# A change to a kernel

A Trainium2 kernel in raw Bass. Each change is traced through the code before it is run; then its result is given, and at the end why.

## The inputs

From the reference program:

~~~python
D_MODEL = 1024
BATCH = 1
SEQ = 256
DEPTH = 2
MEM_LEN = 256
N_EVEN = (DEPTH + 1) // 2
N_ODD = DEPTH // 2
D_FF = 2816
NORM_EPS = 1e-6
ATTN_BLOCK = 128
RET_HEADS = 4
RET_DK = 128
RET_DV = 128
RET_CHUNK = 128
RET_ROPE_BASE = 10000.0
SSM_HEADS = 8
SSM_HEAD_DIM = 64
SSM_D_INNER = SSM_HEADS * SSM_HEAD_DIM
SSM_D_STATE = 64
SSM_GROUPS = 2
SSM_CONV = 4
SSM_CHUNK = 128
SSM_CONV_DIM = SSM_D_INNER + 2 * SSM_GROUPS * SSM_D_STATE
EVEN_SPLITS = (RET_HEADS * RET_DK, RET_HEADS * RET_DK, RET_HEADS * RET_DV, RET_HEADS * RET_DV, SSM_D_INNER, SSM_CONV_DIM, SSM_HEADS)
EVEN_IN = sum(EVEN_SPLITS)
EVEN_MIX = RET_HEADS * RET_DV + SSM_D_INNER
NSA_HEADS = 8
NSA_KV_HEADS = 2
NSA_HEAD_DIM = 64
NSA_CMP_BLOCK = 32
NSA_CMP_STRIDE = 16
NSA_CMP_HIDDEN = 256
NSA_SEL_BLOCK = 64
NSA_TOPN = 16
NSA_WINDOW = 512
NSA_SEL_QBLOCK = 64
NSA_FORCE_SCORE = 1e6
SWA_HEADS = 8
SWA_KV_HEADS = 2
SWA_HEAD_DIM = 64
SWA_WINDOW = 128
ODD_IN = sum(ODD_SPLITS)
XATTN_HEADS = 4
~~~

The reference program's inputs, by name, type and shape:

~~~text
x: float32 [1, 256, 1024]
mem: float32 [1, 256, 1024]
norm_w: float32 [2, 4, 1024]
final_norm_w: float32 [1024]
mem_norm_w: float32 [1024]
ffn_w_gate: float32 [2, 2, 1024, 2816]
ffn_w_up: float32 [2, 2, 1024, 2816]
ffn_w_down: float32 [2, 2, 2816, 1024]
xattn_wq: float32 [2, 1024, 1024]
xattn_wkv: float32 [2, 1024, 2048]
xattn_wo: float32 [2, 1024, 1024]
even_w_in: float32 [1, 1024, 3336]
even_w_out: float32 [1, 1024, 1024]
ssm_conv_w: float32 [1, 4, 768]
ssm_conv_b: float32 [1, 768]
ssm_dt_bias: float32 [1, 8]
ssm_a_log: float32 [1, 8]
ssm_d: float32 [1, 8]
ssm_norm_w: float32 [1, 512]
odd_w_in: float32 [1, 1024, 2072]
odd_w_out: float32 [1, 1024, 1024]
nsa_cmp_pe: float32 [1, 2, 32, 64]
nsa_cmp_w1: float32 [1, 2, 2048, 256]
nsa_cmp_w2: float32 [1, 2, 256, 64]
swa_sinks: float32 [1, 8]
~~~

## The kernel

This version passes the check below. Parts that the changes do not touch are left out, as marked.

~~~python
from contextlib import ExitStack
import numpy as np
import concourse.bass as bass
from concourse import mybir
F32 = mybir.dt.float32
F32R = mybir.dt.float32r
BF16 = mybir.dt.bfloat16
ALU = mybir.AluOpType
ACT = mybir.ActivationFunctionType
AX = mybir.AxisListType
P = 128
SEQ, MEM, D = 256, 256, 1024
TT = SEQ // P
KT = D // P
DFF = 2816
CW = 256
FJ = DFF // CW
CHUNK = KT * CW
EPS = 1e-6
# ... lines 20 to 22 left out
RET_H, DK = 4, 128
SSM_H, HP, NS, SSM_IN = 8, 64, 64, 512
CONV_CH, CONV_W = 768, 4
XT = CONV_CH // P
# ... lines 27 to 41 left out
def shape_constants():
# ... lines 43 to 58 left out
    scale = DK ** -0.5
# ... lines 60 to 89 left out
    for layer in range(2):
# ... lines 91 to 114 left out
def build(nc, d, out):
    at, n_chunks = chunk_plan()
    ctx = ExitStack()
    with ctx:
        def sb(name, shape, dt=F32):
            return ctx.enter_context(nc.sbuf_tensor(name, shape, dt))
        def sem(name):
            return ctx.enter_context(nc.semaphore(name))
        ps = ctx.enter_context(nc.psum_tensor("ps", [P, 8, 512], F32))
        x = sb("x", [P, TT, D])
        xn = sb("xn", [P, TT, D])
        hT = sb("hT", [P, KT, 2, SEQ], F32R)
        hT_hi, hT_lo = hT[:, :, 0, :], hT[:, :, 1, :]
        memT_hi = sb("memT_hi", [P, KT, MEM], F32R)
        memT_lo = sb("memT_lo", [P, KT, MEM], F32R)
        raw = sb("raw", [P, RING, CHUNK])
        w_hi = sb("w_hi", [P, RING, CHUNK], F32R)
        w_lo = sb("w_lo", [P, RING, CHUNK], F32R)
        xk = sb("xk", [P, KT, MEM])
        xv = sb("xv", [P, TT, D])
        consts = sb("consts", [P, CONST_W])
        masks_f = xk[:, 0:3, :].rearrange("p a b -> p (a b)")
        masks = sb("masks", [P, MASK_W], BF16)
        msum = sb("msum", [P, 4])
        msq = sb("msq", [P, 16])
        rstd = sb("rstd", [P, 2])
        neg_half = sb("neg_half", [P, 8])
        half_rstd = sb("half_rstd", [P, 2])
        norm_cols = sb("norm_cols", [P, 9 * KT])
        rstd_mem = sb("rstd_mem", [P, 2])
        first_keys = sb("first_keys", [P, 2, MEM])
        mem_row = sb("mem_row", [P, MEM])
        DT_AT, GATE_AT, SMALL_W = 0, KT * SSM_H, KT * SSM_H + KT * 3 * NH + 120
        small_w = xk[:, :, :].rearrange("p k c -> p (k c)")[:, 1024:1024 + SMALL_W]
        small_w_hi = sb("small_w_hi", [P, SMALL_W], F32R)
        small_w_lo = sb("small_w_lo", [P, SMALL_W], F32R)
# ... lines 151 to 187 left out
        chunks_used = sem("chunks_used")
        small_in = sem("small_in")
        x_in = [sem(f"x_in{t}") for t in range(TT)]
# ... lines 191 to 198 left out
        neg_half_set = sem("neg_half_set")
        sq_done = sem("sq_done")
# ... lines 201 to 205 left out
        x_added = sem("x_added")
        gate_copied, gate_read, gate_scaled = sem("gate_copied"), sem("gate_read"), sem("gate_scaled")
        norm_cols_in, xT_in, memT_in = sem("norm_cols_in"), [sem("xT_in0"), sem("xT_in1")], sem("memT_in")
# ... lines 209 to 222 left out
        act_step, dve_step, pool_step = sem("act_step"), sem("dve_step"), sem("pool_step")
        SETS = {("norm", 0, 1): 0, "mix0": 1, ("norm", 0, 2): 2, ("norm", 0, 3): 3, ("norm", 1, 0): 4,
                ("norm", 1, 1): 5, ("norm", 1, 2): 6, ("norm", 1, 3): 7}
        HALF_DONE = {0: 2, 4: 4, 5: 6, 6: 8, 8: 10}
        BLOCKS = [(0, 0), (0, 1), (1, 0), (1, 1)]
        def nth(v):
            return v - 1 if v else 0
        def norm_no(layer, i):
            return 1 + 4 * layer + i if layer or i else 0
        def keys(layer, i):
            return first_keys[:, :, :] if layer + i == 0 else xk[:, 2 * i:2 * i + 2, :]
        def kv_out(layer, i):
            return (k_read, 4 * layer + i + 1) if i < 4 else (v_read, 4 * layer + i - 3)
        def norm_col(v, k):
            c = (8 if v == 1 else nth(v)) * KT + k
            return norm_cols[:, c:c + 1]
        def w_view(ap):
            return ap.rearrange("(k p) c -> p k c", p=P)
        def pieces_of(name):
            kind = name[0]
            if kind == "even":
                s = name[1]
                col = {"q": 0, "k": 512, "v": 1024, "g": 1536, "z": 2048, "x": 2560}[s[0]] + CW * int(s[1])
# ... lines 246 to 254 left out
            if kind == "cmp":
                kv, half = name[1] // 2, name[1] % 2
# ... lines 257 to 283 left out
        rstd_row = part(6144, [SEQ])
        gu_hi, gu_lo, gu_hi_last, gu_lo_last = (
            arena_r[:, i * 512:(i + 1) * 512].rearrange("p (k c) -> p k c", k=2) for i in range(4))
        class Even:
            xpad = part(0, [XT, SEQ + 3])
# ... lines 289 to 323 left out
        ev = Even
# ... lines 325 to 333 left out
        es = even_sems
# ... lines 335 to 380 left out
        CS_FILL, UNIT_FILL = 3, [(4, 0), (4, 1), (5, 0), (5, 1), (6, 0), (6, 1)]
        OT_BASE = {"cross0": 0, "odd": 4, "cross1": 8}
        UNITS = [(0, 0), (1, 0), (0, 1), (1, 1), (2, 0), (2, 1)]
        PV_AFTER = [1, 3, 4, 5]
        PV_BANK = [7, 7, 7, 0]
# ... lines 386 to 409 left out
        def _(sp):
            def load(n, dst_view, src):
                if n >= RING:
                    sp.wait_ge(lo_done, n - RING + 1)
                sp.dma_start(dst_view, src).then_inc(raw_in[n % RING], 16)
            def named_chunks(first, last):
                for n in range(first, last):
                    if n >= RING:
                        sp.wait_ge(lo_done, n - RING + 1)
                    for (kind, arg), src in pieces_of(named[n]):
                        dst = slot_k(n, arg) if kind == "k" else slot_k(n, CW)[:, :, arg:arg + P]
                        sp.dma_start(dst, src).then_inc(raw_in[n % RING], 16)
            def ffn(layer, which, first=False):
# ... lines 423 to 426 left out
                if first:
                    for kh in range(2):
                        ks = slice(4 * kh, 4 * kh + 4)
                        sp.dma_start(turned_raw[:, ks, :], d["xT"][:, ks, :]).then_inc(xT_in[kh], 16)
                        sp.dma_start(slot_k(base, CW)[:, ks, :], gate[0][:, ks, :])\
                          .then_inc(raw_in[0] if kh else first_in, 16)
# ... lines 433 to 441 stand in the diff
                        if not (first and isinstance(j, int) and j == 0 and c == 0):
                            sp.wait_ge(lo_done, j * 3 + (n - RING + 1))
# ... lines 444 to 449 stand in the diff
                    sp.dma_start(mem_rows, d["mem"][0].rearrange("(t p) c -> p t c", p=P)).then_inc(mem_in, 16)
                    sp.wait_ge(start_done, KT)
                    sp.dma_start(turned_raw, d["memT"][:, :, :]).then_inc(memT_in, 16)
                    tables = small_loads()
                    for j in range(2, 6):
                        turn(j)
                        for dst, src in tables[3 * (j - 2):3 * (j - 1)]:
                            sp.dma_start(dst, src).then_inc(small_in, 16)
                    for j, (a, b) in ((6, (0, 4)), (7, (4, 7))):
                        turn(j)
                        with nc.allow_non_contiguous_dma(reason="a few KB of per-channel columns"):
                            for dst, src in strided_loads()[a:b]:
                                sp.dma_start(dst, src).then_inc(small_in, 16)
# ... lines 463 to 473 left out
            for t in range(TT):
                for h in range(2):
                    sp.wait_ge(xn_done, 2 * t + h + 1)
                    hs = slice(h * 512, (h + 1) * 512)
                    sp.dma_start(out[0, t * P:(t + 1) * P, hs], xn[:, t, hs]).then_inc(out_sent, 16)
            sp.wait_ge(out_sent, 2 * 16 * TT)
        @block.scalar
        def _(act):
            made, steps = [0], [0]
            def step(ins):
                steps[0] += 1
                ins.then_inc(act_step, 1)
                act.wait_ge(act_step, steps[0])
            def hi_upto(limit):
                for n in range(made[0], min(limit, n_chunks)):
                    act.wait_ge(raw_in[n % RING], landed(n))
                    if n >= RING:
                        act.wait_ge(chunks_used, n - RING + 1)
                    for hi, _, src in parts_of(n):
                        ins = nc.scalar.activation(hi, src, ACT.Copy)
                    ins.then_inc(hi_done, 1)
                    made[0] = n + 1
            def squares(v, src, ready, tiles=(0, 1)):
                for t in tiles:
                    for h in range(2):
                        ready(t, h)
                        squared = squares_out[:, t, h, :] if v < 2 else xn[:, t, h * 512:(h + 1) * 512]
                        nc.scalar.activation(squared, src[:, t, h * 512:(h + 1) * 512], ACT.Square,
                                             scale=D ** -0.5, accum_out=msum[:, 2 * t + h:2 * t + h + 1])\
                          .then_inc(sq_done, 1)
            def evac_hi(w, dst, tiles=(0, 1)):
                for t in tiles:
                    for kh in range(2):
                        act.wait_ge(transposed, 4 * w + 2 * t + kh + 1)
# ... lines 508 to 515 stand in the diff
                                             ps[:, 2 * t + kh, k * P:(k + 1) * P], ACT.Copy,
                                             scale=norm_col(v, 4 * kh + k)).then_inc(cols_hi_done, 1)
            def turned_hi(v, dst, ks, done):
                for k in ks:
                    nc.scalar.activation(dst[:, k, :], turned_raw[:, k, :], ACT.Copy,
                                         scale=norm_col(v, k)).then_inc(done, 1)
            def start():
                act.wait_ge(norm_cols_in, 16)
# ... lines 524 to 526 left out
                turned_hi(0, hT_hi, range(4, KT), start_hi)
                act.wait_ge(raw_in[0], landed(0))
                nc.scalar.activation(w_hi[:, 0, CHUNK // 2:], raw[:, 0, CHUNK // 2:], ACT.Copy).then_inc(hi_done, 1)
                made[0] = 1
            def row_copy(v, bank):
                act.wait_ge(row_mm, nth(v) + 1)
# ... lines 533 to 540 stand in the diff
                if ("norm", layer, i) in FILL:
                    kv_chunk(*FILL["norm", layer, i])
            def kv_chunk(layer, i):
                if i >= 4:
                    act.wait_ge(chunks_used, at["kv", layer, i] + 1)
                    act.wait_ge(rstd_done, 4)
                    for t in range(TT):
                        ins = nc.scalar.activation(xv[:, t, (i - 4) * CW:(i - 3) * CW],
                                                   ps[:, KV_BANK[layer][i], t * CW:(t + 1) * CW], ACT.Copy,
                                                   scale=rstd_mem[:, t:t + 1])
                    ins.then_inc(v_read, 1)
                hi_upto(at["kv", layer, i] + 4)
            def ffn(layer, which):
                f, base = 2 * layer + which, at["ffn", layer, which]
                def gate_out(j, used):
                    act.wait_ge(chunks_used, used)
                    if not isinstance(j, int) or j + f:
                        act.wait_ge(gate_read, j + f * FJ)
                    nc.scalar.activation(gate_lo, ps[:, 0:2, SEQ:], ACT.Copy).then_inc(gate_copied, 1)
# ... lines 560 to 564 left out
                def up_out(j, used):
                    act.wait_ge(chunks_used, used)
                    if not isinstance(j, int) or j + f:
                        act.wait_ge(up_read, j + f * FJ)
                    nc.scalar.activation(up_lo, ps[:, 2:4, SEQ:], ACT.Copy).then_inc(up_copied, 1)
                def hidden(count, dst):
                    act.wait_ge(mult_done, count)
                    nc.scalar.activation(dst, gu.rearrange("p (k c) -> p k c", k=2),
                                         ACT.Copy).then_inc(gu_hi_done, 1)
                def turn(j, between=lambda c: None):
                    def split(m):
                        act.wait_ge(raw_in[m % RING], (j - 1) * 16 + landed(m))
                        act.wait_ge(chunks_used, (j - 1) * 3 + (m - RING + 1))
                        nc.scalar.activation(w_hi[:, m % RING, :], raw[:, m % RING, :], ACT.Copy).then_inc(hi_done, 1)
# ... lines 579 to 582 left out
                    up_out(j, j * 3 + (base + 1))
                    split(base + 3 + RING)
                    between(1)
                    act.wait_ge(chunks_used, j * 3 + (base + 2))
                    hidden(j + (f * FJ + 1), gu_hi)
                    split(base + 4 + RING)
                    between(2)
# ... lines 590 to 599 stand in the diff
                if f == 0:
                    for j in range(1, 4):
                        turn(j)
                    turn(4, lambda c: c and squares(1, mem_rows, lambda t, h: act.wait_ge(mem_in, 16), tiles=(c - 1,)))
                    for j in range(5, 7):
                        turn(j)
                    turn(7, lambda c: mem_hi(range(3 * c, min(3 * c + 3, KT))))
# ... lines 607 to 622 left out
            def cross(layer):
                u = 4 * layer
                wq, wo = at["wq", layer, 0], at["wo", layer, 0]
                def exponentials(h):
                    act.wait_ge(xs_["nmax"], u + h + 1)
                    for t in range(TT):
                        nc.scalar.activation(cr.p[:, h, t, :], ps[:, 4 + h, t * MEM:(t + 1) * MEM],
                                             ACT.Exp, bias=cr.nmax[:, 2 * h + t:2 * h + t + 1],
                                             accum_out=cr.rs[:, 2 * h + t:2 * h + t + 1]).then_inc(xs_["p_exp"], 1)
# ... lines 632 to 643 left out
                for h in range(XH):
                    act.wait_ge(xs_["pv_mm"], u + h + 1)
                    nc.scalar.activation(hT_hi[:, 2 * h:2 * h + 2, :],
                                         ps[:, h, :].rearrange("p (a c) -> p a c", a=2),
                                         ACT.Copy).then_inc(oT_hi_done, 1)
# ... lines 649 to 651 left out
            def probs_out(u, h):
                act.wait_ge(xs_["p_T"], u + h + 1)
                nc.scalar.activation(cr.pT[:, h, :, :], ps[:, (3, 1, 2, 3)[h], :].rearrange("p (a c) -> p a c", a=2),
                                     ACT.Copy).then_inc(xs_["pT_done"], 1)
            def even():
                E = at["even", "x0"]
# ... lines 658 to 713 left out
                for t in range(TT):
                    act.wait_ge(es["y_ready"], t + 1)
                    nc.scalar.activation(ev.xdt[:, t, :, :], ev.xh[:, t, :, :], ACT.Square,
                                         accum_out=ev.ssr[:, t:t + 1]).then_inc(es["y_sq"], 1)
# ... lines 718 to 726 left out
            def tokens_out(dst, bank, func):
                for t in range(TT):
                    ins = nc.scalar.activation(dst[:, t, :], ps[:, bank, t * CW:(t + 1) * CW], func,
                                               scale=rstd[:, t:t + 1])
# ... lines 731 to 735 left out
            def odd():
# ... lines 737 to 743 left out
                for c, name in enumerate(ODD_ORDER):
# ... lines 745 to 748 left out
                    if c == 1:
                        act.wait_ge(os_["gate_T"], 1)
                        act.wait_ge(half_done, HALF_DONE[6])
                        for t in range(TT):
                            ins = nc.scalar.activation(od.gates[:, 24 * t:24 * t + 24],
                                                       ps[:, 3, SEQ + 24 * t:SEQ + 24 * t + 24], ACT.Exp,
                                                       scale=half_rstd[:, t:t + 1])
# ... lines 756 to 778 left out
                nc.scalar.activation(od.vc[0:N_CMP, :, :], ps[0:N_CMP, 7, 64:192].rearrange("p (g c) -> p g c", g=2),
                                     ACT.Copy).then_inc(os_["c2_read"], 1)
# ... lines 781 to 785 left out
                for u in range(6):
                    if u < 5:
                        unit_exp(u + 1, 0)
                    for b in range(2):
# ... lines 790 to 792 left out
                        nc.scalar.activation(od.pT[u % 2][:, b, :, :], ps[:, 4 + b, :].rearrange("p (h c) -> p h c", h=4),
                                             ACT.Copy).then_inc(os_["pT_act"], 1)
# ... lines 795 to 802 left out
                    if u in PV_AFTER:
                        r = PV_AFTER.index(u)
                        act.wait_ge(os_["pv_mm"], r + 1)
                        nc.scalar.activation(hT_hi[:, 2 * r:2 * r + 2, :],
                                             ps[:, PV_BANK[r], :].rearrange("p (a c) -> p a c", a=2),
                                             ACT.Copy).then_inc(oT_hi_done, 1)
            def unit_exp(u, t):
# ... lines 810 to 813 left out
                for h in range(4):
                    if t == 0:
                        dst, src = od.p0[i][:, h, :], ps[:, 0, h * P:(h + 1) * P]
                    else:
                        dst, src = od.p1[i][:, h, :], ps[:, 1 + h // 2, (h % 2) * SEQ:(h % 2 + 1) * SEQ]
                    c = 4 * t + h
                    ins = nc.scalar.activation(dst, src, ACT.Exp, bias=od.nmax[i][:, c:c + 1],
                                               accum_out=od.rs[i][:, c:c + 1])
# ... lines 822 to 824 left out
            def small_tables(c):
                if c == 0:
                    act.wait_ge(small_in, SMALL)
                    act.wait_ge(small_w_set, 1)
# ... lines 829 to 836 stand in the diff
            even()
            hi_upto(at["wq", 0, 0] + 1)
            norm(0, 2)
            cross(0)
# ... lines 841 to 851 left out
            squares(9, x, lambda t, h: act.wait_ge(x_added, 4 * 7 + 2 * t + h + 1))
        @block.vector
        def _(dve):
            made, steps, r = [0], [0], [0]
            V = nc.vector
            def step(ins):
                steps[0] += 1
                ins.then_inc(dve_step, 1)
                dve.wait_ge(dve_step, steps[0])
            def lo_upto(limit):
                for n in range(made[0], min(limit, n_chunks)):
                    dve.wait_ge(hi_done, n + 1)
                    for hi, lo, src in parts_of(n):
                        ins = V.tensor_tensor(lo, src, hi.bitcast(F32), ALU.subtract)
                    ins.then_inc(lo_done, 1)
                    made[0] = n + 1
# ... lines 868 to 875 left out
            def weighted_lo(v, w, blocks):
                for t, kh in blocks:
                    b = 2 * t + kh
                    dve.wait_ge(cols_hi_done, 16 * (nth(v) - 1) + 4 * b + 4)
                    for k in range(4):
                        ks, ts = 4 * kh + k, slice(t * P, (t + 1) * P)
                        ins = V.scalar_tensor_tensor(hT_lo[:, ks, ts], ps[:, b, k * P:(k + 1) * P],
# ... lines 883 to 885 left out
            def turned_lo(v, hi, lo, ks, hi_sem, done):
# ... lines 887 to 901 left out
            def evac_lo(w, hi, lo, tiles=(0, 1)):
                for t in tiles:
                    for kh in range(2):
                        dve.wait_ge(hT_hi_done, 2 * t + kh + 1)
                        ks, ts = slice(4 * kh, 4 * kh + 4), slice(t * P, (t + 1) * P)
# ... lines 907 to 912 left out
            def add_residual(last_chunk, coef, norm=None):
                r[0] += 1
                lo_upto(last_chunk + 2)
                for t in range(TT):
                    for h in range(2):
                        if t == 0 or h == 0:
                            dve.wait_ge(row_done, 3 * (r[0] - 1) + 2 * t + h + 1)
                        else:
                            dve.wait_ge(chunks_used, last_chunk + 1)
                        xs = x[:, t, h * 512:(h + 1) * 512]
                        by = coef if isinstance(coef, float) else coef[:, t:t + 1]
                        V.scalar_tensor_tensor(xs, ps[:, 4 + 2 * t + h, :], by, xs,
                                               ALU.mult, ALU.add).then_inc(x_added, 1)
# ... lines 926 to 928 left out
            def ffn(layer, which):
# ... lines 930 to 937 left out
                def up_sum(j):
                    dve.wait_ge(up_copied, j + (f * FJ + 1))
                    V.tensor_tensor(up, up_lo, ps[:, 2:4, 0:SEQ], ALU.add).then_inc(up_read, 1)
# ... lines 941 to 966 left out
                if 0 < f < 3:
                    lo_upto(base + 2)
                    k_out(1, f - 1)
# ... lines 970 to 978 stand in the diff
                if f == 0:
                    for j in range(1, 7):
                        turn(j)
                    turn(7, lambda c: turned_lo(1, memT_hi, memT_lo, range(3 * c, min(3 * c + 3, KT)),
# ... lines 983 to 997 left out
            def cross(layer):
# ... lines 999 to 1010 left out
                def queries_read(i):
                    dve.wait_ge(chunks_used, wq + i + 1)
# ... lines 1013 to 1032 left out
            def rotate(e, i):
                E = at["even", "x0"]
                dve.wait_ge(chunks_used, E + e + 1)
# ... lines 1036 to 1039 left out
                for t in range(TT):
                    c, s = (v[:, t, :].unsqueeze(1).to_broadcast([P, 2, 64]) for v in (cosr, sinr))
                    for r, (which, table) in enumerate(((0, c), (1, s), (0, s), (1, c))):
                        ins = V.scalar_tensor_tensor(ev.rot[r][:, t, :, :], pair[:, t, :, :, which],
                                                     rstd[:, t:t + 1], table, ALU.mult, ALU.mult)
                ins.then_inc(es["rot_read"], 1)
            def even():
                E = at["even", "x0"]
                dve.wait_ge(es["dt_mm"], 1)
# ... lines 1049 to 1060 stand in the diff
                            k = 2 * c + m
                            ins = V.scalar_tensor_tensor(ev.xbcT[:, k, :], ev.xpad[:, k, tap:tap + SEQ],
                                                         conv_w[:, tap, k:k + 1], ev.xbcT[:, k, :],
                                                         ALU.mult, ALU.add)
                            if tap:
                                if m:
# ... lines 1067 to 1079 stand in the diff
                V.scalar_tensor_tensor(ev.dta.rearrange("p (t h) -> p t h", t=TT),
                                       ev.dt.rearrange("p (t h) -> p t h", t=TT), -1.0,
                                       ev.ea.unsqueeze(1).to_broadcast([P, TT, SSM_H]),
                                       ALU.mult, ALU.mult).then_inc(es["dta_done"], 1)
# ... lines 1084 to 1128 left out
                for g, bank in enumerate((0, 2)):
                    ins = V.tensor_tensor(ev.yc[:, 4 * g:4 * g + 4, :], ps[:, bank, 0:256].rearrange(hc, h=4),
# ... lines 1131 to 1156 left out
                for t in range(TT):
                    ins = V.tensor_tensor(ev.o[:, t, :, :], ev.o[:, t, :, :],
# ... lines 1159 to 1167 left out
            def odd():
                def read(name, b):
# ... lines 1170 to 1172 left out
                    if name[0] == "q":
                        dst = od.qn if name[1] == "n" else od.qs
# ... lines 1175 to 1210 left out
                for t in range(TT):
                    for g in range(2):
                        src = ps[:, 4, t * 128:(t + 1) * 128].rearrange("p (m n) -> p m n", m=4)
                        ins = V.tensor_tensor(od.pc[:, t, 4 * g:4 * g + 4, :], src[:, :, g * N_CMP:(g + 1) * N_CMP],
                                              cm[:, t, :].unsqueeze(1).to_broadcast([P, 4, N_CMP]), ALU.mult)
                step(ins)
                for t in range(TT):
                    ins = V.tensor_tensor(od.pc[:, t, :, :], od.pc[:, t, :, :],
# ... lines 1219 to 1225 left out
                for t in range(TT):
                    ins = V.tensor_tensor(od.pc[:, t, :, :], od.pc[:, t, :, :],
# ... lines 1228 to 1255 left out
            def maxima(u):
                a, g = UNITS[u]
                for t in range(TT):
# ... lines 1259 to 1264 left out
                    if a == 2:
# ... lines 1266 to 1268 left out
                        ins = V.tensor_tensor(od.es[u % 2][:, rows], nm, sink, ALU.add)
                    ins.then_inc(os_["nmax_done"], 1)
            def probabilities(u):
# ... lines 1272 to 1282 left out
                for p, f, n in ((od.p0[i], fac[:, 0:4], P), (od.p1[i], fac[:, 4:8], SEQ)):
                    V.tensor_tensor(p, p, f.unsqueeze(2).to_broadcast([P, 4, n]), ALU.mult).then_inc(os_["p_done"], 1)
            def compress_in():
                dve.wait_ge(os_["pick_mm"], 1)
                for kv in range(2):
                    pairs = ps[:, 4, kv * 256:(kv + 1) * 256].rearrange("p (g n i) -> p g n i", g=2, i=8)
                    for half in range(2):
                        for g in range(2):
                            ins = V.tensor_tensor(
# ... lines 1292 to 1323 left out
        def _(pool):
            G = nc.gpsimd
            steps = [0]
            def step(ins):
                steps[0] += 1
                ins.then_inc(pool_step, 1)
                pool.wait_ge(pool_step, steps[0])
            def inv_rms(dst, tmp, src, width, count):
                step(G.tensor_scalar(tmp, src, 1.0 / count, EPS, ALU.mult, ALU.add))
                return G.tensor_tensor(dst, tmp, neg_half[:, 0:width], ALU.pow)
            def norm(v):
                dst = rstd_mem if v == 1 else rstd
                for t in range(TT):
                    pool.wait_ge(sq_done, 4 * v + 2 * t + 2)
                    step(G.tensor_scalar(msq[:, t:t + 1], msum[:, 2 * t:2 * t + 1], msum[:, 2 * t + 1:2 * t + 2], EPS,
                                         ALU.add, ALU.add))
                    G.tensor_tensor(dst[:, t:t + 1], msq[:, t:t + 1], neg_half[:, 0:1],
                                    ALU.pow).then_inc(rstd_done, 1)
                if v in HALF_DONE:
                    pool.wait_ge(rstd_done, 2 * v + 2)
                    G.tensor_scalar(half_rstd[:, :], rstd[:, :], -1.0 if v == 6 else 0.5, None,
                                    ALU.mult).then_inc(half_done, 2)
            def even():
                pool.wait_ge(x_added, 4)
                G.memset(ev.xpad[:, :, 0:CONV_W - 1], 0.0).then_inc(es["xpad_zero"], 1)
                for i in range(4):
                    pool.wait_ge(es["rot_read"], i + 1)
                    a, b, c, e = ev.rot
                    dst = ev.q_rot if i < 2 else ev.k_rot
                    for t in range(TT):
# ... lines 1354 to 1356 left out
                        ins = G.tensor_tensor(dst[:, t, hs, 1, :], r[2], r[3], ALU.add)
# ... lines 1358 to 1378 left out
                    G.tensor_scalar(ev.ld[:, t, h, :], const("after"),
                                    ev.dta[:, 8 * t + h:8 * t + h + 1], None, ALU.mult).then_inc(es["ld_done"], 1)
            G.memset(neg_half[:, :], -0.5).then_inc(neg_half_set, 1)
            pool.wait_ge(neg_half_set, 1)
            G.memset(small_w[:, SMALL_W - 120:], 0.0).then_inc(small_w_set, 1)
# ... lines 1384 to 1388 left out
            for v in range(3, 10):
# ... lines 1390 to 1392 left out
                if v == norm_no(1, 1):
                    pool.wait_ge(hT_done, 4 * SETS["norm", 1, 1] + 4)
                    G.memset(od.kcT, 0.0)
                    G.memset(od.xc_hi_wide[:, 960:].bitcast(F32), 0.0)
                    G.memset(od.xc_lo_wide[:, 960:].bitcast(F32), 0.0).then_inc(os_["zeros_set"], 1)
        @block.tensor
        def _(pe):
            mm = nc.tensor.matmul
            def product3(dst, l_hi, l_lo, r_hi, r_lo, start, stop):
                mm(dst, l_hi, r_hi, start=start, stop=False)
                mm(dst, l_hi, r_lo, start=False, stop=False)
# ... lines 1404 to 1413 stand in the diff
                return last
            def wide_hi(n, bank0, tiles=(0, 1), ks=range(KT)):
                for m in tiles:
                    for k in ks:
                        mm(ps[:, bank0 + m, :], cols(w_hi, n, k, CW, m * P, (m + 1) * P),
                           hT[:, k, :, :].rearrange("p a c -> p (a c)"), start=k == 0, stop=False)
            def wide_hi_rows(n, bank0, t):
                ts = slice(t * P, (t + 1) * P)
                for m in range(2):
                    for k in range(KT):
                        mm(ps[:, bank0 + m, :].rearrange("p (a c) -> p a c", a=2)[:, :, ts],
                           cols(w_hi, n, k, CW, m * P, (m + 1) * P), hT[:, k, :, ts], start=t + k == 0, stop=False)
            def wide_lo(n, bank0):
                for m in range(2):
                    for k in range(KT):
# ... lines 1429 to 1438 stand in the diff
                return last
            def down(n, a_hi, a_lo, first, final, last_bank=None, between=lambda t, h: None):
                for t in range(TT):
# ... lines 1442 to 1454 left out
            def used(ins):
                return ins.then_inc(chunks_used, 1)
# ... lines 1457 to 1464 left out
            def x_ready(v):
                return lambda t, kh: pe.wait_ge(x_added, 4 * (v - 2) + 2 * t + kh + 1)
            def turn_ahead(v, key):
                def between(t, h):
                    if 2 * t + h:
                        transposes(SETS[key], x_ready(v), x, [(0, 2 * t + h - 1)])
                return between
            def norm(v, key):
                if key in FILL:
                    layer, i = FILL[key]
                    transposes(SETS[key], x_ready(v), x, [(1, 0)])
                    if v == 2:
# ... lines 1477 to 1486 stand in the diff
            def rows_of(cols_, bank):
                for t in range(TT):
                    last = mm(ps[:, bank, t * P:(t + 1) * P], cols_[:, t:t + 1].to_broadcast([P, P]), ident,
                              start=True, stop=True)
                return last
            def rstd_rows(v, bank):
                pe.wait_ge(rstd_done, 2 * v + 2)
                rows_of(rstd, bank).then_inc(row_mm, 1)
# ... lines 1495 to 1506 left out
            def ffn(layer, which):
# ... lines 1508 to 1530 left out
                pe.wait_ge(lo_done, base + 1)
                used(wide_lo(base, 0))
                pe.wait_ge(hi_done, base + 2)
# ... lines 1534 to 1540 stand in the diff
                    pe.wait_ge(hi_done, j * 3 + (n + 1 - 3))
# ... lines 1542 to 1547 stand in the diff
                    pe.wait_ge(lo_done, j * 3 + (n + 2 - 3))
                    used(wide_lo(n + 1, 2))
                    pe.wait_ge(lo_done, j * 3 + (n + 3 - 3))
                    if first and 0 < f < 3:
                        pe.wait_ge(*kv_out(1, f - 1))
                    hidden_down(j + f * FJ, n + 2, first, False)
# ... lines 1554 to 1556 left out
                n = base + FFN_CHUNKS - 1
                pe.wait_ge(lo_done, n + 1)
                if f < 3:
                    key = ("norm", layer + which, 1 - which)
# ... lines 1561 to 1575 stand in the diff
            def out_chunks(first_n, waits=None, last_bank=None, between=lambda t, h: None):
                for i in range(4):
                    if waits:
                        waits(i)
# ... lines 1580 to 1582 left out
            def cross(layer):
# ... lines 1584 to 1600 left out
                def turned(h):
# ... lines 1602 to 1605 left out
                    bank = (3, 1, 2, 3)[h]
# ... lines 1607 to 1619 left out
                pe.wait_ge(hT_done, 4 * SETS["norm", layer, 2] + 4)
# ... lines 1621 to 1637 left out
            def even():
                E = at["even", "x0"]
                def project(e, bank_free=None):
                    n = E + e
                    pe.wait_ge(lo_done, n + 1)
                    if bank_free:
                        pe.wait_ge(es[bank_free[0]], bank_free[1])
                    if e < 3:
                        used(to_features(n, ps[:, e % 3, :], hT_hi, hT_lo))
                    else:
# ... lines 1648 to 1655 stand in the diff
                project(2)
                project(3, ("act_read", 1))
                project(4, ("act_read", 2))
                project(5, ("act_read", 3))
# ... lines 1660 to 1759 left out
            def odd():
# ... lines 1761 to 1803 left out
                def compress(i):
                    kv, half = i // 2, i % 2
# ... lines 1806 to 1851 left out
                for u in range(6):
# ... lines 1853 to 1861 left out
                    i, half = UNIT_FILL[u]
# ... lines 1863 to 1911 left out
            def values(r):
                u, bank = PV_AFTER[r], PV_BANK[r]
# ... lines 1914 to 1981 left out
~~~

## The check

Each version is built for the chip and then run in the instruction-level simulator with its race detector on. The run must end, and the outputs must be finite and agree with the reference within bounds. A version can fail by a data race, a semaphore race, a deadlock, NaN or inf, wrong values, a read of memory that it has not written, or a refusal by the build. The simulator fills memory that was never written with NaN and refuses most reads of bytes that still belong to an earlier tile. The race detector takes semaphore waits and drains, with what follows from them, as order. Queue order serves between TensorE's matmuls and transposes, except in the row-tile case below; on another engine it does not order a compute instruction's write after an earlier compute instruction's read, whatever the distance. It also counts as data races, when nothing orders them, two engines on one PSUM bank and 32-partition quadrant, reads included; two matmuls from different row tiles of one tiling mode into one bank and quadrant; and two Pool instructions in which different Q7 cores both read or both write the same 16 partitions, the cores being counted from each operand's start partition. A wait on an engine's compute instruction covers its earlier compute instructions. Most reads of SBUF or PSUM bytes last written under another tensor's name are refused, padding included.

## Change 1, to the kernel above

~~~diff
--- before.py
+++ after.py
@@ -433,9 +433,6 @@
                 else:
                     load(base, slot_k(base, CW), gate[0])
                 load(base + 1, slot_k(base + 1, CW), up[0])
-                if first:
-                    for t in range(TT):
-                        sp.dma_start(x[:, t, :], d["x"][0, t * P:(t + 1) * P, :]).then_inc(x_in[t], 16)
                 def turn(j):
                     for c, (w, width, row) in enumerate(((gate, CW, j + 1), (up, CW, j + 1), (down, D, j))):
                         n = base + 2 + c
@@ -444,6 +441,9 @@
                         sp.dma_start(slot_k(n, width),
                                      w[bass.ds(row, 1)].rearrange("a p k c -> (a p) k c"))\
                           .then_inc(raw_in[n % RING], 16)
+                        if first and isinstance(j, int) and j + c == 0:
+                            for t in range(TT):
+                                sp.dma_start(x[:, t, :], d["x"][0, t * P:(t + 1) * P, :]).then_inc(x_in[t], 16)
                 if first:
                     turn(0)
                     turn(1)
@@ -508,8 +508,8 @@
                         nc.scalar.activation(dst[:, 4 * kh:4 * kh + 4, t * P:(t + 1) * P],
                                              ps[:, 2 * t + kh, :].rearrange("p (k c) -> p k c", c=P),
                                              ACT.Copy).then_inc(hT_hi_done, 1)
-            def weighted_hi(v, w):
-                for t, kh in BLOCKS:
+            def weighted_hi(v, w, blocks):
+                for t, kh in blocks:
                     act.wait_ge(transposed, 4 * w + 2 * t + kh + 1)
                     for k in range(4):
                         nc.scalar.activation(hT_hi[:, 4 * kh + k, t * P:(t + 1) * P],
@@ -533,8 +533,11 @@
                 nc.scalar.activation(rstd_row, ps[:, bank, 0:SEQ], ACT.Copy).then_inc(row_read, 1)
             def norm(layer, i):
                 v = norm_no(layer, i)
-                weighted_hi(v, SETS["norm", layer, i])
-                squares(v, x, lambda t, h: act.wait_ge(x_added, 4 * (v - 2) + 2 * t + h + 1))
+                def added(t, h):
+                    act.wait_ge(x_added, 4 * (v - 2) + 2 * t + h + 1)
+                for t in range(TT):
+                    weighted_hi(v, SETS["norm", layer, i], BLOCKS[2 * t:2 * t + 2])
+                    squares(v, x, added, tiles=(t,))
                 if v == 2:
                     act.wait_ge(mem_row_mm, 1)
                     nc.scalar.activation(mem_row[:, :], ps[:, 5, 0:MEM], ACT.Copy).then_inc(mem_row_done, 1)
@@ -590,10 +593,10 @@
                 hi_upto(base + 3)
                 gate_out(0, base + 1)
                 hi_upto(base + 4)
+                up_out(0, base + 2)
                 if f == 0:
                     squares(0, x, lambda t, h: act.wait_ge(x_in[t], 16))
                 row_copy(norm_no(layer, 3 * which), 5)
-                up_out(0, base + 2)
                 silu(0)
                 hi_upto(base + 5)
                 hidden(f * FJ + 1, gu_hi)
@@ -829,8 +832,10 @@
                     nc.scalar.activation(small_w_hi[:, :], small_w, ACT.Copy)
                 elif c == 1:
                     nc.scalar.activation(masks[:, :], masks_f, ACT.Copy).then_inc(consts_made, 1)
+            act.dma_start(norm_cols[:, :], d["norm_cols"]).then_inc(norm_cols_in, 16)
             act.dma_start(consts[:, 0:P], d["consts"][:, 0:P]).then_inc(ident_in, 16)
-            act.dma_start(norm_cols[:, :], d["norm_cols"]).then_inc(norm_cols_in, 16)
+            act.wait_ge(neg_half_set, 1)
+            nc.scalar.activation(half_rstd[:, :], neg_half[:, 0:2], ACT.Copy)
             start()
             ffn(0, 0)
             norm(0, 1)
@@ -970,9 +975,9 @@
                 lo_upto(base + 3)
                 gate_sum(0)
                 lo_upto(base + 4)
+                up_sum(0)
                 dve.wait_ge(row_read, nth(norm_no(layer, 3 * which)) + 1)
                 gate_scale(0)
-                up_sum(0)
                 product(0)
                 lo_upto(base + 5)
                 hidden_lo(0, gu_hi, gu_lo)
@@ -1049,12 +1054,7 @@
                 V.tensor_copy(ev.dtT[0:SSM_H, :], ps[0:SSM_H, 3, 0:SEQ]).then_inc(es["dtT_done"], 1)
                 dve.wait_ge(row_read, nth(2) + 1)
                 dve.wait_ge(es["xpad_zero"], 1)
-                for c in range(3):
-                    dve.wait_ge(chunks_used, E + c + 1)
-                    V.tensor_tensor(ev.xpad[:, 2 * c:2 * c + 2, CONV_W - 1:],
-                                    ps[:, c, :].rearrange("p (a c) -> p a c", a=2),
-                                    rstd_row.unsqueeze(1).to_broadcast([P, 2, SEQ]), ALU.mult)\
-                     .then_inc(es["xpad_done"], 1)
+                def taps(c):
                     dve.wait_ge(es["act_read"], c + 1)
                     for tap in (2, 1, 0):
                         for m in range(2):
@@ -1067,13 +1067,22 @@
                                     step(ins)
                             elif m:
                                 ins.then_inc(es["conv_done"], 1)
-                    lo_upto(E + c + 4)
-                    if c == 0:
+                for c in range(3):
+                    dve.wait_ge(chunks_used, E + c + 1)
+                    V.tensor_tensor(ev.xpad[:, 2 * c:2 * c + 2, CONV_W - 1:],
+                                    ps[:, c, :].rearrange("p (a c) -> p a c", a=2),
+                                    rstd_row.unsqueeze(1).to_broadcast([P, 2, SEQ]), ALU.mult)\
+                     .then_inc(es["xpad_done"], 1)
+                    if c:
+                        taps(c - 1)
+                    else:
                         dve.wait_ge(es["dt_T"], 1)
                         for t in range(TT):
                             ins = V.scalar_tensor_tensor(ev.dtr[:, 8 * t:8 * t + 8], ps[:, 3, SEQ + 8 * t:SEQ + 8 * t + 8],
                                                          rstd[:, t:t + 1], head_rows[:, 0, :], ALU.mult, ALU.add)
                         ins.then_inc(es["dt_raw"], 1)
+                    lo_upto(E + c + 4)
+                taps(2)
                 dve.wait_ge(es["ln_done"], 1)
                 step(V.scalar_tensor_tensor(ev.dt, ev.dtr, 0.0, ev.ln1p, ALU.max, ALU.add))
                 dve.wait_ge(es["ea_done"], 1)
@@ -1404,10 +1413,10 @@
                 return mm(dst, l_lo, r_hi, start=False, stop=stop)
             def cols(w, n, k, width, lo, hi):
                 return w[:, n % RING, k * width + lo:k * width + hi]
-            def to_features(n, dst, a_hi, a_lo, tiles=(0, 1), col0=0):
+            def to_features(n, dst, a_hi, a_lo, tiles=(0, 1), col0=0, ks=range(KT)):
                 for m in tiles:
                     lo, hi = col0 + m * P, col0 + (m + 1) * P
-                    for k in range(KT):
+                    for k in ks:
                         last = product3(dst[:, m * SEQ:(m + 1) * SEQ],
                                         cols(w_hi, n, k, CW, lo, hi), cols(w_lo, n, k, CW, lo, hi),
                                         a_hi[:, k, :], a_lo[:, k, :], k == 0, k == KT - 1)
@@ -1429,10 +1438,10 @@
                         last = mm(ps[:, bank0 + m, SEQ:], cols(w_lo, n, k, CW, m * P, (m + 1) * P), hT[:, k, 0, :],
                                   start=False, stop=k == KT - 1)
                 return last
-            def to_tokens(n, dst, width, a_hi, a_lo, col0=0, tiles=(0, 1)):
+            def to_tokens(n, dst, width, a_hi, a_lo, col0=0, tiles=(0, 1), ks=range(KT)):
                 for t in tiles:
                     ts = slice(t * P, (t + 1) * P)
-                    for k in range(KT):
+                    for k in ks:
                         last = product3(dst[:, t * width:(t + 1) * width], a_hi[:, k, ts], a_lo[:, k, ts],
                                         cols(w_hi, n, k, CW, col0, col0 + width),
                                         cols(w_lo, n, k, CW, col0, col0 + width), k == 0, k == KT - 1)
@@ -1477,10 +1486,11 @@
                         pe.wait_ge(rstd_done, 4)
                         rows_of(rstd_mem, 5).then_inc(mem_row_mm, 1)
                         pe.wait_ge(memT_done, KT)
-                    kv_half(layer, i, 0)
+                    kv_half(layer, i, 0, range(4))
                     if v == 7:
                         pe.wait_ge(v_read, 7)
                     transposes(SETS[key], x_ready(v), x, [(1, 1)])
+                    kv_half(layer, i, 0, range(4, KT))
                     used(kv_half(layer, i, 1))
                 else:
                     transposes(SETS[key], x_ready(v), x, [(1, 0), (1, 1)])
@@ -1534,7 +1544,8 @@
                 wide_hi(base + 1, 2)
                 pe.wait_ge(lo_done, base + 2)
                 used(wide_lo(base + 1, 2))
-                rstd_rows(v, 5)
+                if f:
+                    rstd_rows(v, 5)
                 def turn(j, first):
                     n = base + 2
                     pe.wait_ge(gate_read, j + f * FJ)
@@ -1542,6 +1553,8 @@
                     wide_hi(n, 0)
                     pe.wait_ge(lo_done, j * 3 + (n + 1 - 3))
                     used(wide_lo(n, 0))
+                    if first and f == 0:
+                        rstd_rows(0, 5)
                     pe.wait_ge(up_read, j + f * FJ)
                     pe.wait_ge(hi_done, j * 3 + (n + 2 - 3))
                     wide_hi(n + 1, 2)
@@ -1561,15 +1574,15 @@
                     hidden_down((f + 1) * FJ, n, False, True, turn_ahead(norm_no(key[1], key[2]), key))
                 else:
                     hidden_down((f + 1) * FJ, n, False, True)
-            def kv_half(layer, i, half):
+            def kv_half(layer, i, half, ks=range(KT)):
                 n, bank = at["kv", layer, i], ps[:, KV_BANK[layer][i], :]
                 pe.wait_ge(lo_done, n + 1)
                 before = [m for m in range(i) if KV_BANK[layer][m] == KV_BANK[layer][i]]
                 if before:
                     pe.wait_ge(*kv_out(layer, before[-1]))
                 if i < 4:
-                    return to_features(n, bank, memT_hi, memT_lo, tiles=(half,))
-                return to_tokens(n, bank, CW, memT_hi, memT_lo, tiles=(half,))
+                    return to_features(n, bank, memT_hi, memT_lo, tiles=(half,), ks=ks)
+                return to_tokens(n, bank, CW, memT_hi, memT_lo, tiles=(half,), ks=ks)
             def kv_chunk(layer, i):
                 kv_half(layer, i, 0)
                 used(kv_half(layer, i, 1))
@@ -1648,8 +1661,8 @@
                         used(to_tokens(n, ps[:, e % 3, :], CW, hT_hi, hT_lo))
                 pe.wait_ge(hT_done, 4 * SETS["norm", 0, 1] + 4)
                 small_features(DT_AT, SSM_H).then_inc(es["dt_mm"], 1)
+                rstd_rows(2, 7)
                 project(0)
-                rstd_rows(2, 7)
                 pe.wait_ge(es["dtT_done"], 1)
                 small_tokens(ev.dtT, SSM_H).then_inc(es["dt_T"], 1)
                 project(1)
~~~

### Trace

1. Hunks in order.
 - SP: the `x` loads (`x_in[t]`) move from before `turn(0)` to after its first chunk.
 - ACT: `weighted_hi` takes `blocks`. `norm` alternates tiles, touching `transposed`, `hT_hi`, banks 0-3, `xn`, `msum` and `sq_done`.
 - ACT and DVE ffn: `up_out(0)` and `up_sum(0)` move ahead of the row work.
 - ACT start: `norm_cols` loads first, and a new Copy goes `neg_half` → `half_rstd`.
 - DVE even: `taps(c)` lags one trip, and `lo_upto` follows the dt work.
 - PE: `ks` is added to `to_features`, `to_tokens` and `kv_half`. `kv_half` half 0 is split around transpose (1,1).
 - PE ffn: `rstd_rows(0,5)` moves into the first turn. In even, `rstd_rows(2,7)` moves before `project(0)`.

2. SP. Can the moved `x` load stall? At j=0, c=0 the guard `not (first and ... j == 0 and c == 0)` skips the wait, so the loads follow chunk `base+2` unconditionally. A loop variable j fails `isinstance`, so the loads are emitted once. `squares(0, ...)` still waits `x_in[t]` at 16. The load precedes the first `lo_done` wait, so it cannot join a cycle.

3. ACT start. `neg_half` comes from Pool's memset, and `act.wait_ge(neg_half_set, 1)` covers the read. Pool later writes `half_rstd` in `norm(0)`. Is that write after write ordered? Pool first waits `sq_done` ≥ 2, which later ACT instructions increment, and a wait covers the engine's earlier ones. Both operands are [128, 2] fp32 in SBUF, which is legal.

4. ffn with f=0. PE's first turn has j=1: `pe.wait_ge(hi_done, j * 3 + (n + 1 - 3))` with n=base+2 asks for base+3.
 - PE finishes chunks base and base+1. ACT `gate_out` needs `chunks_used` base+1 and `up_out` needs base+2. DVE's `gate_sum` gives `gate_read` 1. PE then uses the next gate chunk and reaches `rstd_rows(0, 5)`, which waits `rstd_done` 2.
 - ACT's squares need only `x_in`, Pool needs `sq_done`, `row_copy` needs `row_mm` 1, and DVE `gate_scale` needs `row_read` 1. Before that, DVE needs `up_copied` 1, which ACT posts before the squares. No cycle is found.
 - Bank 5 is overwritten by `hidden_down` later in the turn. Its data comes from `product(0)`, after `row_read`, so the row is read first, as far as the printed lines go.
 - Could `squares_out` alias `up_lo`, now that it is written later? Its location is left out, but `squares(1, ...)` writes it in turn 4 with those buffers live.

5. `kv_half` split. For half 0, k=0..3 starts the group with `k == 0` and k=4..7 ends it with `k == KT - 1`, so each k occurs once. Half 1 starts afterwards. Transposes go to banks 2t+kh; (1,1) is bank 3. The bank for keys is `KV_BANK[layer][i]`, whose values are left out. The groups touch disjoint banks unless the bank is 3, and the old order, in which transpose (1,1) landed after half 0 and before half 1, would already have spoiled that. Repeated waits on `lo_done` and `kv_out` are already met.

6. even on DVE.
 - c=0: `xpad`, then dt (waits `dt_T`), then `lo_upto(E+4)`.
 - c=1: `chunks_used` E+2, `xpad`, `taps(0)` (waits `act_read` 1), `lo_upto(E+5)`.
 - c=2: `xpad`, `taps(1)`, `lo_upto(E+6)`; then `taps(2)`.
 
 Each k of `xbcT` still gets taps 2, 1, 0 with `step` between them. `dt_T` needs `project(0)` and `dtT_done`, both earlier. A cycle would arise if ACT waited `conv_done` c+1 before splitting chunk E+c+3 in any of the three trips; ACT's lines 658 to 713 are left out, so this stays open and is not counted.

7. `rstd_rows(2, 7)` before `project(0)`. It needs `rstd_done` 6, from ACT squares that do not depend on `project(0)`. Bank 7 was the t=1, h=1 residual, read before `x_added` 4; PE's transpose (1,1) waited for that. Closed.

8. ACT `norm`, PSUM side. `cols_hi_done` counts in the order (0,0), (0,1), (1,0), (1,1), as before, and DVE's `weighted_lo` waits 4b+4 per block. Squares between blocks read `x` only. `sq_done` order within a v is unchanged. Closed.

9. ACT `norm`, SBUF side: `msum`. `squares` writes `msum[:, 2t+h]` through `accum_out`; Pool reads `msum[:, 0:1]` and `msum[:, 1:2]` in `norm(v)` for t=0. What orders the v=2 write of columns 0 and 1 after Pool's v=1 read of them?
 - Pool's v=1, t=0 read waits `sq_done` 6, then posts `rstd_done` 3; t=1 posts 4.
 - Old order: ACT ran all four blocks first, so `act.wait_ge(transposed, 4 * w + 2 * t + kh + 1)` reached 4 (w = 0). PE issues transpose (1,1) after `pe.wait_ge(rstd_done, 4)` in the v == 2 branch, which carried Pool's read to ACT.
 - New order: ACT waits `transposed` 1 and 2 only, does the t=0 blocks, waits `x_added` 1, and writes `msum` column 0.
 - Transposes (0,0) and (0,1) come from `turn_ahead` inside the last `hidden_down`, ahead of the `rstd_done` 4 wait. So `transposed` 2 carries nothing of `rstd_done` 3.

10. Another path? `x_added` comes from DVE `add_residual`, which waits `row_done` or `chunks_used` from PE. PE's earlier printed wait on `rstd_done` is 2, from v=0. DVE's `turned_lo` and ACT's `mem_hi` for v=1 are called with no statistic; `turned_hi` shows a column scale only. `half_done` 2 belongs to `norm(0)`. ACT's own `rstd_done` 4 wait is in `kv_chunk` with i ≥ 4, called after the squares of `norm`. ACT lines 607 to 622 and DVE lines 983 to 997 are left out and could hold a wait, but none is printed. The Trainium skill's overview page says engines run in parallel and synchronise only through semaphores; time from turn 4 to the norm is not order.

11. Do other v share this? For v=3 to 9 the preceding statistic feeds `rstd` of the same stream, consumed before the residual that posts `x_added`, so Pool's read is carried. `rstd[:, 0:1]`, now written earlier, has column-0 readers done by `x_added` 2 in `add_residual`. Only v=2 follows the memory norm, whose result is first awaited at `rstd_done` 4. Columns 2 and 3 at v=2 remain covered by `transposed` 4.

12. Weighing. The one defect the printed lines lead to is step 9: ACT's t=0 squares of norm (0, 1) overwrite `msum[:, 0:2]` with no wait chain from Pool's read for the memory norm. The detector goes by semaphores, so it should report this even though the timing is benign. The possible cycle in step 6 rests on unseen lines and ranks below. The forecast is a data race on `msum`, unless a left-out line holds a wait.

Verdict before the run: it fails with a data race (chance of passing: 27 in 100).

### Result

The version failed with a data race.

~~~text
RaceCondition: Single-core race (core 0)
WRITE(msum) without proper synchronization with prior op READ(msum) which is Pool instruction #13, but this WRITE is only synchronized with Pool instructions through #12.
Prior Instruction I-2960 :  PL TensorScalarPtr wait:S[sq_done]>=6 out=[dt.float32@msq_set:[[16, 128], [1, 1]]] in=[dt.float32@msum_set:[[4, 128], [1, 1]], dt.float32@msum_set+1:[[4, 128], [1, 1]], 0.000001] op0=AluOpType.add reverse0=False op1=AluOpType.add reverse1=False apply_transpose=False is_tensor_scalar_addr=False is_scalar_tensor_tensor=False is_tensor_tensor_scan=False negate_second_output=False  update:S[pool_step]++1
Current Instruction I-712 : ACT Activation wait:S[x_added]>=1 out=[dt.float32@xn_set:[[2048, 128], [1, 512]], dt.float32@msum_set:[[4, 128], [1, 1]]] in=[dt.float32@x_set:[[2048, 128], [1, 512]], 0, 0.03125, 0] func=ActivationFunctionType.Square  update:S[sq_done]++1
~~~

## Trying a fix

Step 9 found this fault. Pool's I-2960, waiting `sq_done` ≥ 6, is the memory norm's t=0 read of `msum`; ACT's I-712, waiting `x_added` ≥ 1, is norm (0, 1)'s first square. Column 1's write lacks the same order.

~~~diff
--- before.py
+++ after.py
@@ -534,4 +534,5 @@
             def norm(layer, i):
                 v = norm_no(layer, i)
+                act.wait_ge(rstd_done, 2 * v)
                 def added(t, h):
                     act.wait_ge(x_added, 4 * (v - 2) + 2 * t + h + 1)
~~~

At v=2 the wait asks for `rstd_done` 4, posted after both of Pool's memory-norm reads; later norms wait likewise for their predecessor. Pool's next increment needs squares that follow the wait, so no count is overrun and no cycle appears. The `xn` writes are ordered too, by `x_added`, where printed. The remaining risk is a second fault in the lagged `taps` or moved `rstd_rows`, whose partners are partly left out. Chance of passing: 77 in 100.

The patched version passed the check.

The pass bears out the unordered `msum` write as the fault, and the check met no other fault in the patched version, which was not run on a chip. It cures the fault and keeps the change. `rstd_done` at 2·v stands ahead of `weighted_hi`, though only the squares need it, so it orders more than the fault asks for; by step 11 it adds nothing needed at v=3 to 8. That `x_added` orders the `xn` writes rests on left-out placements.

## Why change 1 failed

The check takes semaphore waits and drains, with what follows from them, as order between two engines, and the Trainium skill's overview page says that engines synchronise only through semaphores. Before the change, PE's wait ahead of transpose (1,1) carried Pool's read to ACT before any square. An overtaken read would give a wrong memory norm on a chip, but several ffn turns lie between, so harm there is unclear (not run).

The trace in hindsight. The forecast of a data race on `msum` was right. Steps 9 and 10 decided it, and both hold: step 9 named the write, the read and the lost order, and step 10 found no other path. Steps 4, 5, 6 and 10 rested partly on left-out lines. "the timing is benign" in step 12 is a guess. The patched version keeps the split `kv_half` and the lagged `taps`, so the doubts in steps 5 and 6 are settled for the check. Step 11's claim for v=3 to 8 was not tested alone, since the patch adds its wait to each call of `norm`; the squares of v=9 are called directly, got no such wait, and the version passed.

To carry over. When a loop over all tiles is split so that a later stage starts after the first tile, list which wait of the old full loop ordered each reused scratch column, and check that it, or another chain of waits, still orders the earlier read before the first write.
